# A change to a kernel

A Trainium2 kernel in raw Bass. Each change is traced through the code before it is run; then its result is given, and at the end why.

## The inputs

From the reference program:

~~~python
D_MODEL = 2048
BATCH = 1
SEQ = 1024
DEPTH = 1
DEC_BATCH = 1
DEC_SEQ = 64
PAST_LEN = 128
CHUNK = 64
D_SSM = D_MODEL // 2
D_ATT = D_MODEL // 2
D_INNER = D_SSM + D_ATT
SSM_GROUP = 16
N_GROUPS = D_SSM // SSM_GROUP
STATE_DIM = 64
HEAD_DIM = 128
N_HEADS = D_ATT // HEAD_DIM
Q_BLOCK = 128
D_PROJ = 2 * D_SSM + 4 * D_ATT + N_HEADS
EPS = 1e-6
F_BIAS_INIT = 3.0
DT_MIN = 0.001
DT_MAX = 0.1
kernel_name = "hymba_s5_fox_streaming_encoder"
~~~

The reference program's inputs, by name, type and shape:

~~~text
x_prompt: float32 [1, 1024, 2048]
x_sample: float32 [1, 64, 2048]
cache_k: float32 [1, 1, 128, 8, 128]
cache_v: float32 [1, 1, 128, 8, 128]
cache_logf: float32 [1, 1, 128, 8]
state_ssm_re: float32 [1, 1, 64, 64]
state_ssm_im: float32 [1, 1, 64, 64]
norm_gain: float32 [1, 2048]
w_in: float32 [1, 2048, 6152]
b_f: float32 [1, 8]
q_norm_gain: float32 [1, 128]
k_norm_gain: float32 [1, 128]
ssm_log_dt: float32 [1, 64]
ssm_a_re: float32 [1, 64, 64]
ssm_a_im: float32 [1, 64, 64]
ssm_b_re: float32 [1, 64, 64, 16]
ssm_b_im: float32 [1, 64, 64, 16]
ssm_c_re: float32 [1, 64, 16, 64]
ssm_c_im: float32 [1, 64, 16, 64]
ssm_d: float32 [1, 64, 16]
w_glu: float32 [1, 1024, 1024]
b_glu: float32 [1, 1024]
ssm_out_norm: float32 [1, 1024]
att_out_norm: float32 [1, 1024]
w_out: float32 [1, 2048, 2048]
~~~

## The kernel

This version passes the check below. Parts that the changes do not touch are left out, as marked.

~~~python
import math
from contextlib import ExitStack
import concourse.bass as bass
import concourse.mybir as mybir
D_MODEL, SEQ, DEC, PAST = 2048, 1024, 64, 128
D_SSM = D_ATT = 1024
NH, HD = 8, 128
NG, GC, NP = 64, 16, 64
D_PROJ = 2 * D_SSM + 4 * D_ATT + NH
EPS = 1e-6
P = 128
TOK = SEQ + DEC
KT = D_MODEL // P
# ... lines 14 to 19 left out
RAW, SPL = 4, 4
PIECE = 2
# ... lines 22 to 24 left out
CT = SEQ + PAST + DEC
PKW = NPR * 4 + 4 * 4 * GC + 1
CW = 384
COLS = ((0, CW), (CW, CW), (2 * CW, TOK - 2 * CW))
# ... lines 29 to 33 left out
def build_kernel(nc, x_prompt, x_sample, cache_k, cache_v, cache_logf, state_ssm_re, state_ssm_im,
# ... lines 35 to 39 left out
    f32, r32, bf16, i32 = mybir.dt.float32, mybir.dt.float32r, mybir.dt.bfloat16, mybir.dt.int32
    ALU, ACT, AX = mybir.AluOpType, mybir.ActivationFunctionType, mybir.AxisListType
    ds = bass.ds
    V, S, G, T = nc.vector, nc.scalar, nc.gpsimd, nc.tensor
# ... lines 44 to 55 left out
    class Order:
        def __init__(self, eng, name):
            self.eng, self.sem, self.base, self.n = eng, sem(name), 0, 0
# ... lines 59 to 64 left out
        def enter(self, it, per):
            self.start, self.per = self.n, per
            self.base = it * per
        def leave(self, count):
            assert self.n - self.start == self.per, ("steps", self.sem, self.n - self.start, self.per)
            self.base, self.n = 0, self.start + self.per * count
    def scratch(name, shape):
        return nc.dram_tensor(name, shape, f32).ap()
    pk_s = scratch("pk_s", [P, 8 * PKW])
    kpad_s = scratch("kpad_s", [P, 240])
    zg_s = scratch("zg_s", [D_SSM, TOK])
    zs_s = scratch("zs_s", [D_SSM, TOK])
    ya_s = scratch("ya_s", [D_ATT, TOK])
    ys_s = scratch("ys_s", [D_SSM, TOK])
# ... lines 79 to 84 stand in the diff
    w_out_v = w_out[0].rearrange("(k p) n -> p k n", p=P)
    with ctx:
# ... lines 87 to 101 left out
        TB = ctx.enter_context(nc.psum_tensor("TB", [P, 5 * 512], f32))
        def group(bank, b, p=slice(0, P)):
            return bank[p, 512 * b:512 * b + COLS[b][1]]
        def cols(a, b):
            return a[:, COLS[b][0]:COLS[b][0] + COLS[b][1]]
# ... lines 107 to 109 left out
        class Weights:
            def __init__(self, tag, view, xh, xl):
                self.view, self.xh, self.xl, self.tag = view, xh, xl, tag
                self.base, self.turns, self.tiles = 0, 0, 0
                self.w_in = [sem(f"{tag}_w_in{i}") for i in range(RAW)]
                self.hi, self.lo, self.mm = sem(f"{tag}_w_hi"), sem(f"{tag}_w_lo"), sem(f"{tag}_w_mm")
                self.done = [sem(f"{tag}_w_done{b}") for b in range(2)]
            def move_on(self, pieces, turns, tiles):
                self.base, self.turns, self.tiles = pieces, turns, tiles
            def load(self, eng, m, s, col, k, view=None, apart=False):
                eng.wait_ge(self.lo, self.base + m + 1)
                if apart:
                    stand(eng, "load")
                eng.dma_start(wraw[:, s % RAW], (self.view if view is None else view)[:, k:k + PIECE, ds(col, P)]).then_inc(self.w_in[s % RAW], 16)
            def split_hi(self, m, s, loads):
                S.wait_ge(self.w_in[s % RAW], 16 * (self.turns + loads))
                S.wait_ge(self.mm, self.base + m + 1)
                S.copy(whi[:, s % SPL], wraw[:, s % RAW]).then_inc(self.hi, 1)
            def split_lo(self, m, s):
                V.wait_ge(self.hi, self.base + m + 1)
                V.tensor_tensor(wlo[:, s % SPL], wraw[:, s % RAW], whi[:, s % SPL].bitcast(f32),
                                ALU.subtract).then_inc(self.lo, 1)
            def multiply(self, m, s, k, first, last, xh=None, xl=None, free=None, bank=None, signal=None):
                xh, xl = (self.xh, self.xl) if xh is None else (xh, xl)
                T.wait_ge(self.lo, self.base + m + 1 + RAW)
                for b, (c, n) in enumerate(COLS):
# ... lines 136 to 146 left out
                ins.then_inc(self.mm, 1)
            def multiplied(self, m):
                return self.base + m + 1 + SPL
            def credit(self, which):
                if which == "pe":
                    T.sem_inc(self.mm, SPL)
# ... lines 153 to 157 left out
        XH, XL = sb("XH", [P, KT, TOK], r32), sb("XL", [P, KT, TOK], r32)
        rows = [P] * (TT - 1) + [DEC]
        with ExitStack() as st:
# ... lines 161 to 174 left out
            pk = sbp("pk", [P, 8, PKW])
            uhi = sbp("uhi", [P, SPL, PIECE, P], r32)
            with ExitStack() as over:
                uraw = over.enter_context(nc.sbuf_tensor("uraw", [P, SPL, PIECE, P], f32))
            ulo = sbp("ulo", [P, SPL, PIECE, P], r32)
            wg = sbp("wg", [P, KT, 2 * NH], r32)
            graw = sbp("graw", [2 * NH, TOK])
            pkf = pk[:].rearrange("p a b -> p (a b)")
            pin = pkf[0:32, 0:5 * P].rearrange("r (i n) -> r i n", i=5)
            vin = pkf[0:34, 5 * P:6 * P]
            wf = pkf[:, 6 * P:7 * P].rearrange("p (k h) -> p k h", k=KT)
            ldt = pkf[0:32, 7 * P:7 * P + 2]
            cin = XLF[:, :, 7 * P:8 * P]
            gain = [a[:, :, 8 * P:TOK] for a in (XHF, XLF)]
# ... lines 189 to 218 left out
        den_in, den_rec, wg_hi, wg_lo, gate_mm, gate_ev, gate_out = (
            sem(n) for n in ("den_in", "den_rec", "wg_hi", "wg_lo", "gate_mm", "gate_ev", "gate_out"))
        def state_space(st):
# ... lines 222 to 250 left out
            HP = KT // PIECE
# ... lines 252 to 266 left out
            def turn(j, s):
                if isinstance(j, int) and j == NJ - 1:
                    return (HP + NPC * j + s - HP) // RAW
                return HP // RAW + j * (NPC // RAW) + s // RAW
# ... lines 271 to 373 left out
            def scalar(act):
# ... lines 375 to 396 left out
                def x_split(m):
                    n = rows[m]
                    for b in range(4):
                        act.wait_ge(x_t, 4 * m + b + 1)
                        S.copy(XH[:, 4 * b:4 * b + 4, m * P:m * P + n],
                               TB[:, b * 512:(b + 1) * 512].rearrange("p (k t) -> p k t", k=4)[:, :, 0:n]
                               ).then_inc(x_hi, 1)
                def take_c(i):
                    act.wait_ge(c_t, i + 1)
                    act.wait_ge(wg_lo, 1)
                    S.copy(pk[:, :, NPR * 4 + 128 + 64 * i:NPR * 4 + 192 + 64 * i],
                           GB[:, 1024:1536].rearrange("p (j c) -> p j c", j=8)).then_inc(c_ev, 1)
                def gate_out_of(b):
                    act.wait_ge(gate_mm, b + 1)
                    S.copy(cols(graw, b), TB[0:2 * NH, 4 * 512:4 * 512 + COLS[b][1]]).then_inc(gate_ev, 1)
                    act.wait_ge(gate_ev, b + 1)
                    act.dma_start(cols(fg_s, b), cols(graw, b)).then_inc(gate_out, 16)
                x_square(0)
                for m in range(TT):
                    if m + 1 < TT:
                        x_square(m + 1)
                    x_split(m)
                    if m == 0:
                        act.wait_ge(ld_wf, 16)
                        S.copy(wg[:, :, 0:NH], wf).then_inc(wg_hi, 1)
                    if m == 2:
                        for p in range(SPL):
                            W.split_hi(p, p, 1)
                    if m == 3:
                        act.wait_ge(ld_u, 16)
                        for p in range(SPL):
                            S.copy(uhi[:, p], uraw[:, p]).then_inc(W.hi, 1)
# ... lines 429 to 441 left out
                def take_u(u, tile, count, stored=None):
# ... lines 443 to 446 left out
                    S.copy(UP[:, :, 0:CW // L], group(GB, 0).rearrange("p (n t) -> p t n", t=L)).then_inc(e["ga"], 1)
                    act.wait_ge(W.done[1], tile + 1)
                    S.copy(UP[:, :, CW // L:2 * CW // L], group(GB, 1).rearrange("p (n t) -> p t n", t=L)).then_inc(e["ga"], count)
                def gelu_step(j, taken):
# ... lines 451 to 456 left out
                    S.activation(zt(G0[:, SEQ:TOK]), ty[:, :, NB + 1:SC], ACT.Gelu).then_inc(e["z_act"], 1)
                    act.wait_ge(e["z_act"], j + 1)
                    act.dma_start(zg_s[ds(j * P, P), :], G0[:, 0:TOK]).then_inc(e["zg_out"], 16)
# ... lines 460 to 465 left out
                def body(j, at, last):
                    for s in range(HP if last else 0, NPC):
                        m = number(j, s)
                        if s == at["first"]:
                            act.wait_ge(e["ls_mm"], j + 1)
                            S.copy(LS[:, 0:4], TB[:, 0:512].rearrange("p (a b) -> p a b", a=4)).then_inc(e["ls_act"], 1)
                        if s == HP - 1:
                            take_u(j + 1, 2 * j + 1, 1, j)
                        if s == NPC - 1:
                            zs = YT[:, 0:TOK]
                            act.wait_ge(e["z_act"], j if last else j + 1)
                            for b in range(3):
                                if b < 2:
                                    act.wait_ge(W.done[b], 2 * j + (2 if last else 3))
                                else:
                                    act.wait_ge(W.mm, W.multiplied(m))
                                S.activation(cols(zs, b), group(GB, b), ACT.Silu).then_inc(e["ga"], 1)
# ... lines 483 to 510 left out
                        if s == at["y"]:
                            act.wait_ge(e["y_mm"], j + 1)
                            S.copy(Y[:, 0:3], TB[:, 3 * 512:3 * 512 + 3 * SC].rearrange("p (g c) -> p g c", g=3))
                            S.copy(Y[:, 6:8], TB[:, 0:2 * SC].rearrange("p (g c) -> p g c", g=2)).then_inc(e["y_act"], 1)
# ... lines 515 to 518 left out
                gate_out_of(1)
                act.wait_ge(e["zero_done"], 2)
                act.dma_start(kpad_s[:, 0:112], KS[:, 0:112]).then_inc(e["kpad_out"], 16)
                act.wait_ge(x_t, 4 * TT)
                take_u(0, 0, 2)
                for s in range(SPL):
                    W.split_hi(HP + s, s, turn(0, s))
                act.wait_ge(st_pk, 16)
                gate_out_of(2)
                with act.Fori(0, NJ - 1) as j:
                    o.enter(j, len(FULL["table"]))
                    body(j, FULL, False)
                o.leave(NJ - 1)
# ... lines 532 to 539 left out
            def vector(dve):
# ... lines 541 to 558 left out
                def x_rest(m):
                    n = rows[m]
                    for b in range(4):
                        dve.wait_ge(x_hi, 4 * m + b + 1)
                        tb = TB[:, b * 512:(b + 1) * 512].rearrange("p (k t) -> p k t", k=4)[:, :, 0:n]
                        V.tensor_tensor(XL[:, 4 * b:4 * b + 4, m * P:m * P + n], tb,
                                        XH[:, 4 * b:4 * b + 4, m * P:m * P + n].bitcast(f32),
                                        ALU.subtract).then_inc(x_lo, 1)
                dve.wait_ge(ld_par, 16 * 11)
                V.tensor_copy(pin[:, 2].rearrange("r (g p) -> r g p", g=2),
                              ldt.unsqueeze(2).to_broadcast([32, 2, NP])).then_inc(dt_bc, 1)
                dve.wait_ge(ident_done, 2)
                V.tensor_reduce(delta[:], ident[:].rearrange("p (g c) -> p c g", c=GC), AX.X, ALU.add)
# ... lines 572 to 575 left out
                for m in range(TT):
                    if m + 1 < TT:
                        x_scale(m + 1)
                    x_rest(m)
                    if m == 1:
                        dve.wait_ge(wg_hi, 1)
                        V.tensor_tensor(wg[:, :, NH:2 * NH], wf, wg[:, :, 0:NH].bitcast(f32), ALU.subtract).then_inc(wg_lo, 1)
                    if m == 2:
                        for p in range(SPL):
                            W.split_lo(p, p)
                        dve.wait_ge(den_in, 1)
                        V.reciprocal(cf[:, 6], cf[:, 2]).then_inc(den_rec, 1)
                    if m == 3:
# ... lines 589 to 596 left out
                        for p in range(SPL):
                            dve.wait_ge(W.hi, SPL + p + 1)
                            V.tensor_tensor(ulo[:, p], uraw[:, p], uhi[:, p].bitcast(f32), ALU.subtract).then_inc(W.lo, 1)
# ... lines 600 to 627 left out
                def rest_u(u, m, stored=None):
                    dve.wait_ge(W.mm, W.multiplied(m))
                    dve.wait_ge(e["us_io"], 16 * (1 + L) * u)
                    if stored is not None:
                        dve.wait_ge(e["zg_out"], 16 * stored)
                    n = SEQ - 2 * CW
                    V.memset(UP[:, :, NB:NB + 1], 0.0)
                    V.tensor_copy(UP[:, :, 2 * CW // L:NB], GB[:, 1024:1024 + n].rearrange("p (n t) -> p t n", t=L))
                    V.tensor_copy(UP[:, :, NB + 1:SC], GB[:, 1024 + n:1024 + n + DEC].rearrange("p (n t) -> p t n", t=L)
                                  ).then_inc(e["gd"], 1)
# ... lines 638 to 643 left out
                def body(j, at, last):
                    for s in range(HP if last else 0, NPC):
# ... lines 646 to 658 left out
                        if s == at["s"]:
# ... lines 660 to 665 left out
                            V.tensor_tensor(SS[:, 0], M1[:, 0], M2[:, 1], ALU.subtract).then_inc(e["g_done"], 1)
# ... lines 667 to 676 left out
                        if s == at["h"]:
# ... lines 678 to 682 left out
                            V.tensor_tensor(H[NP:P, 0::2, 1:HC], h4(SS, 1, 0), h4(M2, 0, 0), ALU.subtract).then_inc(e["h_dve"], 1)
# ... lines 684 to 703 left out
                V.tensor_copy(PJ[:], pk[:, 0]).then_inc(e["pj_in"], 16)
                V.memset(BD[:], 0.0).then_inc(e["zero_done"], 1)
                V.memset(KS[:, 0:112], 0.0).then_inc(e["zero_done"], 1)
                dve.wait_ge(e["zero_done"], 2)
                prepare(0)
                dve.wait_ge(st_pk, 16)
                prepare_q(0)
                rest_u(0, HP - 1)
                prepare_q(1)
                for s in range(SPL):
                    W.split_lo(HP + s, s)
                dve.wait_ge(W.mm, W.multiplied(HP - 1))
                V.memset(H[:, :, 0:1], 0.0).then_inc(e["zero_done"], 1)
                dve.wait_ge(e["zero_done"], 3)
                with dve.Fori(0, NJ - 1) as j:
# ... lines 719 to 726 left out
            def gpsimd(pool):
# ... lines 728 to 781 left out
                pool.wait_ge(wg_hi, 1)
                pool.wait_ge(wg_lo, 1)
# ... lines 784 to 878 left out
            def tensor(pe):
# ... lines 880 to 887 left out
                def tiles(m):
                    n = rows[m]
                    pe.wait_ge(xs_done, m + 1)
                    for b in range(4):
                        if m:
                            pe.wait_ge(x_lo, 4 * (m - 1) + b + 1)
                        for k in range(4):
                            c = b * 512 + k * P
                            ins = T.transpose(TB[:, c:c + n], x_in(m, b)[:, k], ident[0:n, 0:n])
                        ins.then_inc(x_t, 1)
                def gate(b, ks=range(KT)):
                    c, n = COLS[b]
                    if ks[0] == 0:
                        pe.wait_ge(wg_lo, 1)
                        if b:
                            pe.wait_ge(gate_ev, b)
                    for k in ks:
                        for x in (XH, XL):
                            ins = T.matmul(TB[0:2 * NH, 4 * 512:4 * 512 + n], wg[:, k], x[:, k, c:c + n],
                                           start=k == 0 and x is XH, stop=k == KT - 1 and x is XL)
                    if ks[-1] == KT - 1:
                        ins.then_inc(gate_mm, 1)
                def first_tile(b, half):
                    c, n = COLS[b]
                    pe.wait_ge(x_lo, 4 * min(3 * b + 3, TT))
# ... lines 913 to 916 left out
                    for p in range(SPL * half, SPL * (half + 1)):
# ... lines 918 to 923 left out
                        if b == 2:
                            ins.then_inc(W.mm, 1)
# ... lines 926 to 953 left out
                def fin_step(j):
                    pe.wait_ge(e["fb_ready"], j + 1)
                    pe.wait_ge(e["y_dve"], j + 1)
                    T.transpose(TB[0:16, 4 * 512:4 * 512 + P], FB[:], ident[:]).then_inc(e["fin_mm"], 1)
# ... lines 958 to 1019 left out
        def attention(st, W, past):
# ... lines 1021 to 1031 left out
            VR = sbp("VR", [P, TOK])
# ... lines 1033 to 1035 left out
            ZR = sbp("ZR", [P, TOK])
            onesr = sbp("onesr", [P, P], r32)
# ... lines 1038 to 1040 left out
            with ExitStack() as over:
                OHI = over.enter_context(nc.sbuf_tensor("OHI", [P, ORING, NW], r32))
                OLO = over.enter_context(nc.sbuf_tensor("OLO", [P, ORING, NW], r32))
            QN, KN = sbp("QN", [P, TOK]), sbp("KN", [P, TOK])
            VT = sbp("VT", [P, TT, P])
            NCB = sbp("NCB", [P, CT])
# ... lines 1047 to 1058 stand in the diff
                     "pt_mm", "pt_act", "pt_dve", "o_mm", "y", "v_mm", "v_act", "v_dve", "k_mm", "k_act", "k_dve",
                     "in", "zs_in", "ys_out", "k_out", "v_out", "y_out", "ysq", "sqa", "init", "qg", "sqf", "sql", "or", "g_in", "g_a", "g_d", "g_t", "g_ev", "g_cum", "g_neg", "g_out")
            e = {n: sem("att_" + n) for n in names}
            spent = [(ld_gain, 32), (ld_u, 16), (ld_par, 16 * 11), (ld_b, 16 * 4), (ld_c, 16 * 16), (ld_wf, 16), (ld_x[TT - 1], 16), (gate_out, 48),
                     (ident_done, 2), (par_t, 1), (par_ev, 2), (dt_bc, 1), (sq_done, TT), (xs_done, TT), (x_t, 4 * TT),
                     (x_hi, 4 * TT), (x_lo, 4 * TT), (arg_done, 1), (trg_abs, 1), (sqrt_done, TT), (trg_in, 1),
                     (trg_sin, 1), (c_t, 2), (c_ev, 2), (pk_done, 1), (den_in, 1), (den_rec, 1), (wg_hi, 1), (wg_lo, 1),
                     (gate_mm, 3), (gate_ev, 3)]
# ... lines 1067 to 1113 left out
            TMP = wraw[0:DEC, 2:4].rearrange("p a b c -> p (a b c)")
            def raw(slot):
                return slot.bitcast(f32)
            ROWS = (0, 1, 2, 8, 3, 4, 5, 6, 7)
            S_AT = (0, 3, 5, 7, 10, 13, 16, 21, 24)
# ... lines 1119 to 1124 stand in the diff
            REC = 8
            REC_AT = ((11, 12, 13, 14, 15, 16, 17, 18), (22, 22, 23, 23, 25, 25, 26, 26))
            QN_AT, KN_AT, YSQ_AT, KT_AT, VT_AT = 18, 27, 29, 29, 31
            RW = TOK // REC
# ... lines 1129 to 1132 left out
            def keys(i):
                return (P * (i + 1), P) if i < NR - 1 else (PAST + DEC, DEC)
# ... lines 1135 to 1141 left out
            def sync(sp, state_space):
# ... lines 1143 to 1153 left out
                def load_z(k):
                    sp.wait_ge(W.mm, W.multiplied(GLU0 - NPC // 4 + k // PIECE))
                    sp.dma_start(raw(XL[:, k]), zg_s[k * P:(k + 1) * P, :]).then_inc(zin[k], 16)
                def load_ya(k):
                    sp.wait_ge(W.mm, W.multiplied(GLU0 - NPC // 4 + (KG + k) // PIECE))
                    sp.wait_ge(e["y_out"], 16 * (k + 1))
                    sp.dma_start(raw(XL[:, KG + k]), ya_s[k * P:(k + 1) * P, :]).then_inc(yain[k], 16)
                def load_ys(k):
                    sp.wait_ge(W.mm, W.multiplied(OUT0 - GP + k // PIECE))
                    sp.wait_ge(e["ys_out"], 16 * (k + 1))
                    sp.dma_start(raw(XL[:, k]), ys_s[k * P:(k + 1) * P, :]).then_inc(ysin[k], 16)
                def out_load(c):
# ... lines 1166 to 1168 left out
                    if q == 0:
                        if i < ORING:
                            sp.wait_ge(e["o_mm"], NR * NH)
                        else:
                            sp.wait_ge(W.mm, W.multiplied(OUT0 - 1))
                    elif i < KG - 1:
                        sp.wait_ge(f["freed"], stands["freed"] + (KG - 1) * (q - 1) + i + 1)
# ... lines 1176 to 1210 left out
                    sp.wait_ge(f["ev"], stands["ev"] + NA * (NQ - 1) + t + 1)
                    sp.dma_start(rows_of((y_prompt, y_sample), t, j), residual_of(t)).then_inc(f["end_out"], 16)
# ... lines 1213 to 1225 stand in the diff
                pool.wait_ge(e["g_neg"], 2)
                pool.dma_start(nc_s[:, 0:SEQ], cum0).then_inc(e["g_out"], 16)
                pool.dma_start(nc_s[:, SEQ:CT], cum1).then_inc(e["g_out"], 16)
                pool.wait_ge(e["g_out"], 64)
                def part(h, gemm, att, ha):
                    if att:
                        pool.wait_ge(e["y"], NR * (ha + 1))
                        stand(pool, "pool")
                        if gemm:
                            pool.dma_start(ya_s[ds(ha * P, P), :], ZR[:]).then_inc(e["y_out"], 16)
                        pool.wait_ge(e["ysq"], ha + 1)
                        G.tensor_tensor(SQA[:], SQA[:], (SQ if gemm else QG)[:], ALU.add).then_inc(e["sqa"], 1)
                        pool.wait_ge(e["sqa"], ha + 1)
                    if gemm:
# ... lines 1240 to 1243 left out
                        G.tensor_copy(QN[:], QR[:]).then_inc(e["qn"], 1)
# ... lines 1245 to 1250 left out
                        pool.dma_start(NCB[:], nc_s[ds(h, 1), :].to_broadcast([P, CT])).then_inc(e["in"], 16)
                        for n, src, po, so in (("v", VT, v_prompt, v_sample), ("k", KO, k_prompt, k_sample)):
# ... lines 1253 to 1257 left out
                            pool.dma_start(so[0, 0].rearrange("p h d -> p (h d)")[:, ds(h * P, P)],
                                           src[0:DEC, TT - 1]).then_inc(e[n + "_out"], 16)
# ... lines 1260 to 1280 left out
                def sample_tile(dst, k):
                    for src, c in ((YH, 0), (YL, DEC)):
                        G.tensor_copy(dst[:, :, c:c + DEC], src[:, k:k + KG, SEQ:TOK]).then_inc(f["yst"], 1)
# ... lines 1284 to 1289 left out
                pool.wait_ge(W.mm, W.multiplied(OUT0 - 1))
# ... lines 1291 to 1301 left out
            def scalar(act, tail):
# ... lines 1303 to 1312 left out
                def split_z(k):
                    act.wait_ge(zin[k], 32)
                    S.copy(ZH[:, k], raw(XL[:, k])).then_inc(e["zhi"], 1)
                def split_ya(k):
                    if k < KG - 1:
                        act.wait_ge(yain[k], stands[f"yain{k}"] + 16)
                        S.activation(YH[:, KG + k], raw(XL[:, KG + k]), ACT.Copy, scale=vec[:, 24 + k:25 + k]).then_inc(f["yahi"], 1)
                    else:
                        act.wait_ge(e["y"], NR * NH)
                        S.activation(YH[:, KG + k], ZR[:], ACT.Copy, scale=vec[:, 24 + k:25 + k]).then_inc(f["yahi"], 1)
                def split_ys(k):
                    if k < KG - 1:
                        act.wait_ge(ysin[k], 48)
                        S.activation(YH[:, k], raw(XL[:, k]), ACT.Copy, scale=vec[:, 16 + k:17 + k]).then_inc(f["yshi"], 1)
                    else:
                        act.wait_ge(e["yg"], stands["yg"] + KG)
                        act.wait_ge(W.mm, W.multiplied(OUT0 - 1))
                        S.activation(YH[:, k], SG[:], ACT.Copy, scale=vec[:, 16 + k:17 + k]).then_inc(f["yshi"], 1)
                def out_hi(c):
                    out_loaded(act, c)
# ... lines 1333 to 1338 stand in the diff
                            for k in Z_AT[s]:
                                split_z(k)
                        if not gemm and s % GP == GP - 1:
# ... lines 1342 to 1345 left out
                            else:
                                act.wait_ge(e["qg"], 2)
                            for b in range(3):
                                if b < 2:
                                    act.wait_ge(W.done[b], W.tiles + 4 * NH + n + 1)
                                else:
                                    act.wait_ge(W.mm, W.multiplied(NH * NPC + s))
                                S.activation(cols(SG, b), group(GB, b), ACT.Tanh, bias=vec[:, 8 + n:9 + n], scale=0.5
                                             ).then_inc(e["sig"], 1)
                        if gemm and s in (7, 15, 23):
# ... lines 1356 to 1358 left out
                            for b in range(2):
                                act.wait_ge(W.done[b], W.tiles + 4 * h + s // 8 + 1)
                                S.copy(cols(raw, b), group(GB, b)).then_inc(e["ga"], 1)
                        if gemm and s == NPC - 1:
                            if att:
                                act.wait_ge(e["y_out"], 16 * h)
                            for b in range(3):
                                if b < 2:
                                    act.wait_ge(W.done[b], W.tiles + 4 * h + 4)
                                else:
                                    act.wait_ge(W.mm, W.multiplied(h * NPC + s))
                                S.activation(cols(ZR, b), group(GB, b), ACT.Silu).then_inc(e["ga"], 1)
                        if gemm:
                            m = s + SPL
                            W.split_hi(h * NPC + m, m, h * (NPC // RAW) + m // RAW + 1)
                            if not att:
                                tail(s)
# ... lines 1376 to 1387 stand in the diff
                        if gemm and s in RT_AT:
                            w = RT_AT[s]
                            table(ACT.Sqrt)
                            act.wait_ge(e["ss_mm"], 2 * h + w + 1)
                            S.activation(SQ[:, 0:SEQ], TB[:, 0:SEQ], ACT.Sqrt, bias=epsc[:], scale=1.0 / HD)
                            S.activation(SQ[:, SEQ:TOK], TB[:, 3 * 512:3 * 512 + DEC], ACT.Sqrt, bias=epsc[:],
                                         scale=1.0 / HD).then_inc(e["rt"], 1)
                            table(ACT.Exp)
                        if att and s in S_AT:
                            i, p = row_at(s, S_AT)
# ... lines 1398 to 1401 left out
                        if att and s == KPT_AT:
                            act.wait_ge(e["kpt_mm"], ha + 1)
                            S.copy(KPT[:], TB[:, 1024:1024 + PAST]).then_inc(e["kpt"], 1)
                        if att and s in T_AT:
                            i, p = row_at(s, T_AT)
                            act.wait_ge(e["pt_mm"], NR * ha + p + 1)
                            if i < NR - 1:
                                b = min(i + 1, 4) * P
                                S.copy(PT[:, 0:b], TB[:, 1024:1024 + b]).then_inc(e["pt_act"], 1)
                            else:
                                S.copy(PT[:, 0:DEC], TB[:, 1024:1024 + DEC])
                                S.copy(PT[0:DEC, P:P + DEC], TB[0:DEC, 1024 + P:1024 + P + DEC]).then_inc(e["pt_act"], 1)
# ... lines 1414 to 1422 left out
                        if att and s == YSQ_AT:
# ... lines 1424 to 1428 left out
                            S.activation((SQ if gemm else QG)[:], ZR[:], ACT.Square).then_inc(e["ysq"], 1)
                        if gemm and s == KT_AT:
# ... lines 1431 to 1433 left out
                            S.copy(KO[0:DEC, TT - 1], TB[0:DEC, 4 * 512:4 * 512 + P]).then_inc(e["k_act"], 1)
# ... lines 1435 to 1443 left out
                        if gemm and s == VT_AT:
# ... lines 1445 to 1447 left out
                            S.copy(VT[0:DEC, TT - 1], TB[0:DEC, 4 * 512:4 * 512 + P]).then_inc(e["v_act"], 1)
# ... lines 1449 to 1470 left out
                def take_low(q):
# ... lines 1472 to 1474 left out
                    else:
                        act.wait_ge(W.mm, W.multiplied(OUT0 - 1))
                    S.copy(TMP, out_bank(NA * q + 4, slice(DEC, P))).then_inc(f["tmp"], 1)
# ... lines 1478 to 1482 left out
            def vector(dve, tail):
                o = Order(dve, "dve_att")
                def gate_glu(n):
                    dve.wait_ge(e["sig"], stands["sig"] + 3 * n + 3)
                    dve.wait_ge(e["zs_in"], 32 * (n + 1))
                    V.scalar_tensor_tensor(SG[:], SG[:], 1.0, ZG[:], ALU.add, ALU.mult).then_inc(e["y1"], 1)
                    dve.wait_ge(e["y1"], stands["y1"] + n + 1)
# ... lines 1490 to 1506 stand in the diff
                        V.tensor_copy(lfs[:, 0:PAST], TB[0:NH, 512:512 + PAST]).then_inc(e["g_cum"], 1)
# ... lines 1508 to 1514 stand in the diff
                        dve.wait_ge(e["g_cum"], 4)
                        V.tensor_scalar(cum1, cum1, -1.0, None, ALU.mult).then_inc(e["g_neg"], 1)
                def out_lo(c):
                    dve.wait_ge(f["hi"], stands["hi"] + c + 1)
                    hi, lo, src = out_slot(c)
                    V.tensor_tensor(lo, src, hi.bitcast(f32), ALU.subtract).then_inc(f["lo"], 1)
# ... lines 1521 to 1528 left out
                def rest_z(k):
                    dve.wait_ge(e["zhi"], stands["zhi"] + k + 1)
                    V.tensor_tensor(ZL[:, k], raw(XL[:, k]), ZH[:, k].bitcast(f32), ALU.subtract).then_inc(e["zlo"], 1)
                def rest_ya(k):
                    dve.wait_ge(f["yahi"], stands["yahi"] + k + 1)
                    V.scalar_tensor_tensor(YL[:, KG + k], raw(XL[:, KG + k]) if k < KG - 1 else ZR[:], vec[:, 24 + k:25 + k],
                                           YH[:, KG + k].bitcast(f32), ALU.mult, ALU.subtract).then_inc(f["yalo"], 1)
                def rest_ys(k):
                    dve.wait_ge(f["yshi"], stands["yshi"] + (k + 1) % KG + 1)
# ... lines 1538 to 1543 stand in the diff
                            for k in Z_AT[s]:
                                rest_z(k)
                        if not gemm and s % GP == 0 and s:
                            gate_glu(s // GP - 1)
                        if gemm and s in (7, 15, 23):
                            dve.wait_ge(W.mm, W.multiplied(h * NPC + s))
                            raw = {7: QR, 15: KR, 23: VR}[s]
                            if s == 7 and att:
                                dve.wait_ge(e["qn"], h)
                            V.tensor_copy(cols(raw, 2), group(GB, 2)).then_inc(e["gd"], 1)
                        if gemm:
                            m = s + SPL
                            W.split_lo(h * NPC + m, m)
                            if not att:
                                tail(s)
                                if s == 6:
                                    state_space_over(dve)
                                    V.tensor_scalar(qg[:], vec[:, 32:33], HD ** -0.5, None, ALU.mult).then_inc(e["qg"], 1)
                                    V.tensor_scalar(vec[:, 8:16], vec[:, 8:16], 0.5, None, ALU.mult).then_inc(e["qg"], 1)
                                    dve.wait_ge(e["qg"], 2)
# ... lines 1564 to 1575 left out
                        if att and s in S_AT:
# ... lines 1577 to 1595 left out
                            V.tensor_scalar(PR[0:n, 0:w], PR[0:n, 0:w], rrec[0:n], None, ALU.mult).then_inc(e["pn"], 1)
                        if att and s in T_AT and 4 <= row_at(s, T_AT)[0] < NR - 1:
                            i, p = row_at(s, T_AT)
                            dve.wait_ge(e["pt_mm"], NR * ha + p + 1)
                            V.tensor_copy(PT[:, 512:P * (i + 1)], TB[:, 1536:1024 + P * (i + 1)]).then_inc(e["pt_dve"], 1)
                        if gemm and s in SQ_AT:
# ... lines 1602 to 1612 left out
                            V.tensor_tensor(SQL[:], SQ[:], SQH[:].bitcast(f32), ALU.subtract).then_inc(e["sql"], 1)
# ... lines 1614 to 1625 left out
                        if gemm and s == QN_AT:
                            V.scalar_tensor_tensor(QR[:], QR[:], qg[:], SQ[:], ALU.mult, ALU.mult).then_inc(e["qn_r"], 1)
                        if gemm and s == KN_AT:
                            V.scalar_tensor_tensor(KN[:], KR[:], vec[:, 33:34], SQ[:], ALU.mult, ALU.mult).then_inc(e["kn"], 1)
# ... lines 1630 to 1682 left out
                for q in range(NQ):
# ... lines 1684 to 1690 left out
                    if q + 1 < NQ:
                        for c in range(KG * (q + 1) + 6, KG * (q + 2)):
# ... lines 1693 to 1698 stand in the diff
                                if s == 0:
                                    if att:
# ... lines 1701 to 1708 left out
                            W.multiply(h * NPC + s, s, k, k == 0, k == KT - PIECE, free=free if k == 0 else None)
                        else:
# ... lines 1711 to 1716 left out
                                pe.wait_ge(e["zlo"], stands["zlo"] + PIECE * (s + 1))
                            W.multiply(GLU0 + s, s, PIECE * (s % GP), s % GP == 0, s % GP == GP - 1, ZH, ZL,
# ... lines 1719 to 1726 stand in the diff
                                ins = T.transpose(TB[0:n, m * NH:(m + 1) * NH], fx[:, m * P:m * P + n], ident[0:NH, 0:NH])
                            ins.then_inc(e["g_t"], 1)
                        if gemm and s - 1 in RT_AT:
                            pe.wait_ge(e["rt"], 2 * h + RT_AT[s - 1] + 1)
                        if gemm and s in SS_AT:
# ... lines 1732 to 1734 left out
                            if att:
# ... lines 1736 to 1742 left out
                            parts = ((0, 0, 512), (512, 512, 512), (SEQ, 3 * 512, DEC))
# ... lines 1744 to 1788 left out
                        if att and s == KPT_AT:
                            pe.wait_ge(e["in"], 48 * (ha + 1))
                            pe.wait_ge(e["pt_act"], NR * ha + sum(t < s for t in T_AT))
                            T.transpose(TB[:, 1024:1024 + PAST], CK[:], ident[:]).then_inc(e["kpt_mm"], 1)
# ... lines 1793 to 1808 left out
                        if gemm and s in (KT_AT, VT_AT):
                            src, base, name = (KN, 0, "k") if s == KT_AT else (VR, 1024, "v")
# ... lines 1811 to 1948 left out
~~~

## The check

Each version is built for the chip and then run in the instruction-level simulator with its race detector on. The run must end, and the outputs must be finite and agree with the reference within bounds. A version can fail by a data race, a semaphore race, a deadlock, NaN or inf, wrong values, a read of memory that it has not written, or a refusal by the build. The simulator fills memory that was never written with NaN and refuses most reads of bytes that still belong to an earlier tile.

## Change 1, to the kernel above

~~~diff
--- before.py
+++ after.py
@@ -79,6 +79,7 @@
     us_s = scratch("us_s", [P, L * SC])
     vs_s = scratch("vs_s", [P, L * SC])
     fg_s = scratch("fg_s", [2 * NH, TOK])
+    lf_s = scratch("lf_s", [NH, TOK])
     nc_s = scratch("nc_s", [NH, SEQ + PAST + DEC])
     w_in_v = w_in[0].rearrange("(k p) n -> p k n", p=P)
     w_glu_v = w_glu[0].rearrange("(k p) n -> p k n", p=P)
@@ -1047,12 +1048,16 @@
             PR = sbp("PR", [P, SEQ])
             PT = sbp("PT", [P, SEQ])
             CK, CV, KPT = sbp("CK", [PAST, P]), sbp("CV", [PAST, P]), sbp("KPT", [P, PAST])
-            qg, bf = sbp("qg", [P, 1]), sbp("bf", [NH, 1])
+            qg, bf = sbp("qg", [P, 1]), sbp("bf", [P, 1])
             mx, md, nmx, rsum, rrec = (sbp(n, [P, 1]) for n in ("mx", "md", "nmx", "rsum", "rrec"))
             DM = sbp("DM", [P, P])
             NPC = 4 * KT // PIECE
             NR = 9
-            fx, fl, fe, one8, cum0, cum1, lfs = (KN[0:NH], ZR[0:NH], NCB[0:NH, 0:TOK], QN[0:NH, 0:SEQ], PR[0:NH], PT[0:NH, 0:PAST + DEC],
+            PARTS = P // NH
+            FT = TOK // PARTS
+            FG = NCB[:, 0:2 * FT].rearrange("p (y t) -> p y t", y=2)
+            gx, gl, ge = (PR[:, P * i:P * i + FT] for i in range(3))
+            fx, one8, cum0, cum1, lfs = (KN[0:NH], QN[0:NH, 0:SEQ], PR[0:NH], PT[0:NH, 0:PAST + DEC],
                                                  PT[0:NH, 512:512 + PAST + DEC])
             cl, lt = CK[:, 0:NH], KPT[:, 0:TT * NH].rearrange("p (m h) -> p m h", h=NH)
             names = ("ga", "gd", "sq", "ss_mm", "rt", "qn_r", "qn", "kn", "kpt_mm", "kpt", "s_mm", "nmx", "exp", "pn",
@@ -1119,6 +1124,8 @@
             T_AT = (2, 4, 6, 8, 12, 15, 18, 23, 26)
             O_AT = (3, 5, 7, 9, 13, 16, 19, 24, 27)
             KPT_AT = 5
+            ROW_AT = {True: (S_AT, T_AT, O_AT),
+                      False: ((0, 2, 5, 8, 11, 14, 17, 21, 24), (1, 4, 7, 10, 13, 16, 19, 23, 26), (2, 5, 8, 11, 14, 17, 20, 24, 27))}
             SQ_AT = {8: (0, QR), 19: (1, KR)}
             SS_AT = {9: (0, 4), 20: (1, 7)}
             RT_AT = {9: 0, 20: 1}
@@ -1213,13 +1220,16 @@
                 sp.wait_ge(f["end_out"], 16 * NA)
             def gpsimd(pool):
                 state_space_over(pool)
-                pool.dma_start(fx[:], fg_s[0:NH, :]).then_inc(e["g_in"], 16)
-                pool.dma_start(fl[:], fg_s[NH:2 * NH, :]).then_inc(e["g_in"], 16)
-                pool.dma_start(bf[:], b_f.rearrange("o h -> h o")).then_inc(e["g_in"], 16)
+                pool.dma_start(FG, fg_s.rearrange("(y h) (s t) -> (h s) y t", y=2, s=PARTS)).then_inc(e["g_in"], 16)
+                pool.dma_start(bf[:], b_f.rearrange("o (h x) -> h o x", x=1).to_broadcast([NH, PARTS, 1])).then_inc(e["g_in"], 16)
                 pool.dma_start(cl, cache_logf[0, 0]).then_inc(e["g_in"], 16)
                 G.memset(one8, 1.0).then_inc(e["init"], 1)
                 G.memset(SQA[:], 0.0).then_inc(e["init"], 1)
                 pool.wait_ge(e["init"], 2)
+                pool.wait_ge(e["g_d"], 4)
+                pool.dma_start(lf_s.rearrange("h (s t) -> (h s) t", s=PARTS), gx).then_inc(e["g_in"], 16)
+                pool.wait_ge(e["g_in"], 64)
+                pool.dma_start(fx[:], lf_s).then_inc(e["g_in"], 16)
                 pool.wait_ge(e["g_ev"], 2)
                 pool.dma_start(logf_prompt[0, 0].rearrange("(m p) h -> p m h", p=P), lt[:, 0:TT - 1]).then_inc(e["g_out"], 16)
                 pool.dma_start(logf_sample[0, 0], lt[0:DEC, TT - 1]).then_inc(e["g_out"], 16)
@@ -1333,6 +1343,7 @@
                     hi, _, src = out_slot(c)
                     S.copy(hi, src).then_inc(f["hi"], 1)
                 def part(h, gemm, att, ha):
+                    S_AT, T_AT, O_AT = ROW_AT[gemm]
                     last = isinstance(h, int) and h == NH - 1
                     for s in range(NPC):
                         if last and s in Z_AT:
@@ -1376,12 +1387,12 @@
                                 if s == 6:
                                     state_space_over(act)
                                     S.copy(onesr[:], ones[:].to_broadcast([P, P])).then_inc(e["or"], 1)
-                            if not att and s == 8:
+                            if not att and s == 10:
                                 act.wait_ge(e["g_d"], 2)
-                                S.activation(fe[:], fl[:], ACT.Exp).then_inc(e["g_a"], 1)
-                            if not att and s == 9:
+                                S.activation(ge, gl, ACT.Exp).then_inc(e["g_a"], 1)
+                            if not att and s == 11:
                                 act.wait_ge(e["g_d"], 3)
-                                S.activation(fe[:], fe[:], ACT.Ln).then_inc(e["g_a"], 1)
+                                S.activation(ge, ge, ACT.Ln).then_inc(e["g_a"], 1)
                         elif s + SPL < KG * GP:
                             m = NH * NPC + s + SPL
                             W.split_hi(m, m, m // RAW + 1)
@@ -1490,17 +1501,17 @@
                     V.scalar_tensor_tensor(SG[:], SG[:], 0.5, ZS, ALU.mult, ALU.mult).then_inc(e["yg"], 1)
                 def gates(s):
                     if s == 7:
-                        dve.wait_ge(e["g_in"], 64)
-                        V.scalar_tensor_tensor(fx[:], fx[:], bf[:], fl[:], ALU.add, ALU.add).then_inc(e["g_d"], 1)
+                        dve.wait_ge(e["g_in"], 48)
+                        V.scalar_tensor_tensor(gx, FG[:, 0], bf[:], FG[:, 1], ALU.add, ALU.add).then_inc(e["g_d"], 1)
                         dve.wait_ge(e["g_d"], 1)
-                        V.scalar_tensor_tensor(fl[:], fx[:], -1.0, fx[:], ALU.mult, ALU.min).then_inc(e["g_d"], 1)
-                    if s == 8:
+                        V.scalar_tensor_tensor(gl, gx, -1.0, gx, ALU.mult, ALU.min).then_inc(e["g_d"], 1)
+                    if s == 10:
                         dve.wait_ge(e["g_a"], 1)
-                        V.tensor_scalar(fe[:], fe[:], 1.0, None, ALU.add).then_inc(e["g_d"], 1)
-                    if s == 10:
+                        V.tensor_scalar(ge, ge, 1.0, None, ALU.add).then_inc(e["g_d"], 1)
+                    if s == 12:
                         dve.wait_ge(e["g_a"], 2)
-                        V.scalar_tensor_tensor(fx[:], fx[:], 0.0, fe[:], ALU.min, ALU.subtract).then_inc(e["g_d"], 1)
-                    if s == 12:
+                        V.scalar_tensor_tensor(gx, gx, 0.0, ge, ALU.min, ALU.subtract).then_inc(e["g_d"], 1)
+                    if s == 16:
                         dve.wait_ge(e["g_t"], 1)
                         V.tensor_copy(lt[:, 0:TT - 1], TB[:, 0:64].rearrange("p (m h) -> p m h", h=NH)).then_inc(e["g_ev"], 1)
                         V.tensor_copy(lt[0:DEC, TT - 1], TB[0:DEC, 64:72]).then_inc(e["g_ev"], 1)
@@ -1508,7 +1519,7 @@
                         V.tensor_copy(lfs[:, PAST:], fx[:, SEQ:TOK]).then_inc(e["g_cum"], 1)
                         dve.wait_ge(e["init"], 1)
                         V.tensor_tensor_scan(cum0, one8, fx[:, 0:SEQ], 0.0, ALU.mult, ALU.add).then_inc(e["g_cum"], 1)
-                    if s == 13:
+                    if s == 17:
                         dve.wait_ge(e["g_cum"], 3)
                         V.tensor_tensor_scan(cum1, one8[:, 0:PAST + DEC], lfs, 0.0, ALU.mult, ALU.add).then_inc(e["g_cum"], 1)
                         V.tensor_scalar(cum0, cum0, -1.0, None, ALU.mult).then_inc(e["g_neg"], 1)
@@ -1538,6 +1549,7 @@
                     V.scalar_tensor_tensor(YL[:, k], raw(XL[:, k]) if k < KG - 1 else SG[:], vec[:, 16 + k:17 + k],
                                            YH[:, k].bitcast(f32), ALU.mult, ALU.subtract).then_inc(f["yslo"], 1)
                 def part(h, gemm, att, ha):
+                    S_AT, T_AT, O_AT = ROW_AT[gemm]
                     last = isinstance(h, int) and h == NH - 1
                     for s in range(NPC):
                         if last and s in Z_AT:
@@ -1693,6 +1705,7 @@
                             out_lo(c)
             def tensor(pe, tail):
                 def part(h, gemm, att, ha):
+                    S_AT, T_AT, O_AT = ROW_AT[gemm]
                     for s in range(NPC):
                         if gemm:
                             def free(b):
@@ -1719,8 +1732,8 @@
                                        free=free if s % GP == 0 else None)
                         if gemm and not att:
                             tail(s)
-                        if gemm and not att and s == 11:
-                            pe.wait_ge(e["g_d"], 4)
+                        if gemm and not att and s == 15:
+                            pe.wait_ge(e["g_in"], 80)
                             T.transpose(TB[0:NH, 512:512 + PAST], cl, ident[:])
                             for m in range(TT):
                                 n = min(P, TOK - m * P)
~~~

### Trace

1. Hunks, in order.
 - Scratch: adds DRAM `lf_s` [8, 1088].
 - Buffers: `bf` grows from [8, 1] to [128, 1]. `PARTS` = 16 and `FT` = 68. `FG` is `NCB[:, 0:136]`. `gx`, `gl`, `ge` are `PR` columns 0:68, 128:196 and 256:324. `fl` and `fe` go.
 - `ROW_AT`: a second set of row steps for parts without gemm.
 - gpsimd: new `FG` and `bf` loads, a store of `gx` to `lf_s`, a reload into `fx`; `g_in` reaches 80.
 - scalar, vector and tensor `part`: local `S_AT`, `T_AT`, `O_AT`. Gate steps move: act 8, 9 to 10, 11; vector 8, 10, 12, 13 to 10, 12, 16, 17; PE 11 to 15, waiting `g_in` 80.

2. Does the `FG` load put the right bytes in place? `fg_s` is [16, 1088], viewed as y, h, s, t with strides 8·1088, 1088, 68, 1. Since 16·68 = 1088, (h s) merges into one stride of 68 with 128 steps. Partition 16h+s receives row h and row 8+h of piece s, each 68 floats. The destination `FG` is [128, 2, 68] with partitions in dim 0, which agrees. `NCB` has CT = 1024+128+64 = 1216 columns, so 136 fit. `state_space_over(pool)` precedes the load, as it preceded the old `fg_s` reads. Closed by that line for its order.

3. Is the `bf` load legal? `b_f` [1, 8] becomes [8, 1, 1], then [8, 16, 1] by a zero-step broadcast. The destination `bf[:]` is [128, 1]. Both sides have 128 elements in order 16h+s, which matches the partition meaning of `FG`. The ranks differ. The Trainium skill's DMA page treats the two access patterns' dims separately and reports transfers whose sides are split differently, and lets a source repeat. The engine therefore has no objection. Whether the builder compares shapes is not shown; this stays a residual risk, not a finding. Partition bytes of `bf` are unchanged at 4.

4. Semaphore `g_in`. Three loads give 48, and vector waits 48. Could the fourth increment fill in for a missing early one? The fourth DMA is issued after `pool.wait_ge(e["g_d"], 4)`, and `g_d` 1 follows vector's wait on 48. So 48 can only mean all three. Pool then waits 64, all four landed, before `pool.dma_start(fx[:], lf_s)`, so the DRAM read follows the write. The fifth gives 80, PE's count. `cl` is covered too. No mixed increments.

5. Values. `gx` = hi + b + lo; `gl` = min(-x, x); act takes exp; vector adds 1; act takes Ln; vector forms min(x, 0) minus that. This is log-sigmoid, per element, so the layout does not matter. The store "(h s) t" writes all 128·68 = 8704 words of `lf_s`, equal to 8·1088. `fx` reads rows h whole. No word is unwritten. `scalar_tensor_tensor` inputs are all SBUF, partition 0 start, with a [P, 1] scalar: legal.

6. Do `gx`, `gl`, `ge` clash with `cum0` = `PR[0:NH]`? The scan into `cum0` is at vector step 16 after `g_t` 1. `g_t` follows PE's wait for `g_in` 80, which follows pool's wait at 64, when the store's read of `gx` had landed. `gl` is last read by act's Exp, `g_a` 1, waited at step 10; `ge` by act's Ln, `g_a` 2, and then by vector's `g_d` 4 instruction, on which pool waits. All reads precede the scan through semaphores. Old contents of `PR`: `state_space_over` runs at step 6 on both act and vector, before steps 7 and 10.

7. `NCB` and `KN` reuse. The head load of `NCB` by pool comes after `pool.wait_ge(e["g_neg"], 2)`, long after `g_d` 1. `KN` is rewritten by vector at step 27, after `fx`'s vector reads at step 16 and PE's transposes (`g_t`). `one8` in `QN` is rewritten by pool's `G.tensor_copy(QN[:], QR[:])`, after `g_neg` 2. Closed.

8. Does the moved chain deadlock? Vector 7 gives `g_d` 2; act 10 gives `g_a` 1; vector 10 gives `g_d` 3; act 11 gives `g_a` 2; vector 12 gives `g_d` 4; pool stores and reloads; PE 15 passes; vector 16 and 17 give `g_ev`, `g_cum`, `g_neg`. Each engine reaches its step with weight splits made four steps ahead: act's step s needs multiply s, and PE's multiply s precedes its gate wait. In `attention` Pool holds nothing before that point but `state_space_over(pool)`, the gate work and `init`. The chain only goes forward.

9. PSUM at PE step 15: transposes write `TB` bank 0 (72 columns) and bank 1. The step 9 sum of squares used banks 0, 1 and 3; act's Sqrt reads them, and PE waits `rt` at step 10. The next sum of squares is at PE step 20, and its `SQL` operand is written by vector. Vector reads bank 0 and 1 at step 16 and at step 17 waits `g_cum` 3, before its step 19 work in `SQ_AT`. The exact waits at PE 20 are left out, but vector's reads still sit before that step 19 work. Nothing printed opens a conflict. Act's Exp and Ln now follow the step 9 Sqrt; `table(ACT.Exp)` restores that side and values do not depend on it.

10. New row steps without gemm: S (0, 2, 5, 8, 11, 14, 17, 21, 24), T (1, 4, 7, 10, ...), O (2, 5, 8, 11, ...). Is T after S and O after T for each p? p=0: 0, 1, 2; p=3: 8, 10, 11; p=6: 17, 19, 20; p=8: 24, 26, 27. Yes, and T of p always precedes S of p+1, as in the old table. S of p+1 and O of p share a step, a pattern the old table also had at 3, 5 and 7. O3 with S4 at 11 is new as a coincidence (old 9 and 10), but the pair is of that same kind.

11. `KPT_AT` 5: the wait `NR * ha + sum(t < s for t in T_AT)` counts T steps 1 and 4, two. The old table counted 2 and 4, two. Act has made both copies by step 4. T2 comes at 7 with `KPT` between T1 and T2 as before, and row 8 (p=3) scores at 8, after it. T0 at step 1 needs `pn` from vector step 0, which needs act's exp of step 0 and PE's scores of step 0: no cycle. `ROW_AT[gemm]` is bound first in each `part`, so all three engines use one table. Row order is unchanged, so semaphore counts by p hold. The remaining left-out waits in these blocks cannot be checked.

12. Weighing. No fault follows from the printed lines. The riskiest new access is the overwrite of `gx` by the `cum0` scan while a DMA could read it; `pool.wait_ge(e["g_in"], 64)` with PE's wait at 80 closes it. The residual doubts are the rank difference of the `bf` DMA (a build refusal) and left-out waits around the denser row table. The forecast is a pass.

Verdict before the run: it passes the check (chance of passing: 77 in 100).

### Result

The version passed the check. It also gave the right result on a Trainium2 chip.

## Why change 1 passed

A near version was refused by the build:

~~~text
ValueError: Your last dimension for in_b_f ap.ap=[[1, 8], [0, 16], [8, 1]] isn't contiguous! This results in O(n) DMAs for 1 element each. Fix or silence with `dma_start(..., allow_slow_non_contiguous=True)` or `with nc.allow_non_contiguous_dma(reason=...)`, which add [1, 1] padding
  line 1961, in kernel: build_kernel(nc, *args)
  line 1929, in build_kernel: @block.gpsimd
  line 1932, in _: second[3](pool)
  line 1227, in gpsimd: pool.dma_start(bf[:], b_f.rearrange("o h -> h o").unsqueeze(1).to_broadcast([NH, 16, 1])).then_inc(e["g_in"], 16)
~~~

From that version to this one (the hunks that bear on the fault; 17 others are left out):

~~~diff
--- before.py
+++ after.py
@@ -1222,15 +1221,13 @@
             def gpsimd(pool):
                 state_space_over(pool)
-                parts = fg_s.rearrange("(q y h) (s t) -> y (h s) q t", q=4, y=4, s=16)
-                for y in range(2):
-                    pool.dma_start(FG[:, 4 * y:4 * y + 4], parts[2 + y]).then_inc(e["g_in"], 16)
-                pool.dma_start(bf[:], b_f.rearrange("o h -> h o").unsqueeze(1).to_broadcast([NH, 16, 1])).then_inc(e["g_in"], 16)
+                pool.dma_start(FG, fg_s.rearrange("(y h) (s t) -> (h s) y t", y=2, s=PARTS)).then_inc(e["g_in"], 16)
+                pool.dma_start(bf[:], b_f.rearrange("o (h x) -> h o x", x=1).to_broadcast([NH, PARTS, 1])).then_inc(e["g_in"], 16)
                 pool.dma_start(cl, cache_logf[0, 0]).then_inc(e["g_in"], 16)
                 G.memset(one8, 1.0).then_inc(e["init"], 1)
                 G.memset(SQA[:], 0.0).then_inc(e["init"], 1)
                 pool.wait_ge(e["init"], 2)
-                pool.wait_ge(e["g_d"], 5)
-                pool.dma_start(lf_s.rearrange("h (s t) -> (h s) t", s=16), gx).then_inc(e["g_in"], 16)
-                pool.wait_ge(e["g_in"], 80)
+                pool.wait_ge(e["g_d"], 4)
+                pool.dma_start(lf_s.rearrange("h (s t) -> (h s) t", s=PARTS), gx).then_inc(e["g_in"], 16)
+                pool.wait_ge(e["g_in"], 64)
                 pool.dma_start(fx[:], lf_s).then_inc(e["g_in"], 16)
                 pool.wait_ge(e["g_ev"], 2)
~~~

The line most easily broken is the `bf` load. Each partition 16h+s needs head h's bias, so `b_f` is read with a zero step. The change writes `b_f.rearrange("o (h x) -> h o x", x=1).to_broadcast([NH, PARTS, 1])`. Splitting x off h gives x a step of 1, and the broadcast falls on `o`, so the pattern is [[1, 8], [0, 16], [1, 1]].

The near version wrote `b_f.rearrange("o h -> h o").unsqueeze(1).to_broadcast([NH, 16, 1])`. There `o`, whose step is 8, stayed last, and the message prints `[[1, 8], [0, 16], [8, 1]]` and refuses it as not contiguous. Both name the same 128 elements; only the last dim's step differs. The deciding rule comes from the message: a last dim must be contiguous or explicitly allowed. The DMA page gives the cost behind it, one descriptor per element.

The earlier kernel's `b_f.rearrange("o h -> h o")` built without the broadcast; the message does not say why.

The added DRAM round trip holds by the code: `pool.wait_ge(e["g_d"], 4)` orders the store after `gx`, `pool.wait_ge(e["g_in"], 64)` orders the reload after the store, and PE's wait on 80 covers `fx`.

The trace in hindsight. The forecast was right. Steps 4 and 6 decided it: three loads give 48, the store 64, the reload 80, and `cum0` overwrites `gx` only behind that chain. Step 3 reached legality without testing the last dim's step, which is what the near version's message is about; its open doubt, the ranks of the `bf` load, is settled by the build.

Step 10 is false in "S of p+1 and O of p share a step": for p=6 the new O is at 20 and the new S of p=7 at 21. All other pairs through p=7 do share one.

Steps 2, 9 and 11 rested partly on left-out waits. The pass found no fault there on this run.

To carry over. When a DMA source gains a zero-step broadcast over a tiny rearranged tensor, write out its step and count pairs and check that the last dim has step 1, even where its count is 1.
